# A change to a kernel

A Trainium2 kernel in Tile. Each change is traced through the code before it is run; then its result is given, and at the end why.

## The inputs

From the reference program:

~~~python
D_MODEL = 1024
BATCH = 1
SEQ = 1024
DEPTH = 1
RWKV_WIDTH = D_MODEL // 2
RWKV_HEAD = 64
RWKV_HEADS = RWKV_WIDTH // RWKV_HEAD
DECAY_RANK = 64
AAA_RANK = 64
GATE_RANK = 128
RWKV_SPLITS = (RWKV_WIDTH, 2 * RWKV_WIDTH, 3 * RWKV_WIDTH,
               3 * RWKV_WIDTH + DECAY_RANK, 3 * RWKV_WIDTH + DECAY_RANK + AAA_RANK)
N_RWKV_COLS = 3 * RWKV_WIDTH + DECAY_RANK + AAA_RANK + GATE_RANK
LNX_EPS = 64e-5
S5_WIDTH = D_MODEL // 2
S5_GROUP = 16
S5_GROUPS = S5_WIDTH // S5_GROUP
S5_STATE = 64
STEP_MIN = 1e-3
STEP_MAX = 1e-1
N_IN_COLS = N_RWKV_COLS + S5_WIDTH + 2 * D_MODEL
D_FF = 256 * ((8 * D_MODEL // 3 + 255) // 256)
CONV_WIDTH = 3
NORM_EPS = 1e-6
kernel_name = 'hybrid_rwkv7_s5_gated_merge_convffn'
~~~

The reference program's inputs, by name, type and shape:

~~~text
x: float32 [1, 1024, 1024]
norm_mix_pre: float32 [1, 1024]
norm_mix_post: float32 [1, 1024]
norm_ffn_pre: float32 [1, 1024]
norm_ffn_post: float32 [1, 1024]
w_in: float32 [1, 1024, 4352]
b_gate: float32 [1, 2048]
rwkv_shift_mu: float32 [1, 1792]
rwkv_w0: float32 [1, 512]
rwkv_w2: float32 [1, 64, 512]
rwkv_a0: float32 [1, 512]
rwkv_a2: float32 [1, 64, 512]
rwkv_g2: float32 [1, 128, 512]
rwkv_k_k: float32 [1, 512]
rwkv_k_a: float32 [1, 512]
rwkv_r_k: float32 [1, 8, 64]
rwkv_lnx_w: float32 [1, 512]
rwkv_lnx_b: float32 [1, 512]
s5_a_re: float32 [1, 32, 64]
s5_a_im: float32 [1, 32, 64]
s5_b_re: float32 [1, 32, 64, 16]
s5_b_im: float32 [1, 32, 64, 16]
s5_c_re: float32 [1, 32, 16, 64]
s5_c_im: float32 [1, 32, 16, 64]
s5_d: float32 [1, 512]
s5_log_step: float32 [1, 32]
s5_w_glu: float32 [1, 512, 512]
s5_b_glu: float32 [1, 512]
w_branch_rwkv: float32 [1, 512, 1024]
w_branch_s5: float32 [1, 512, 1024]
w_out: float32 [1, 1024, 1024]
ffn_w_up: float32 [1, 1024, 5632]
ffn_conv_w: float32 [1, 3, 5632]
ffn_conv_b: float32 [1, 5632]
ffn_w_down: float32 [1, 2816, 1024]
~~~

## The kernel

This version passes the check below. Parts that the changes do not touch are left out, as marked.

~~~python
import math
from contextlib import ExitStack
import numpy as np
import concourse.bass as bass
import concourse.tile as tile
from concourse import mybir
F32 = mybir.dt.float32
F32R = mybir.dt.float32r
I32 = mybir.dt.int32
AF = mybir.ActivationFunctionType
ALU = mybir.AluOpType
AX = mybir.AxisListType
PSUM = bass.MemoryType.PSUM
DRAM = bass.MemoryType.DRAM
D = 1024
T = 1024
NK = D // 128
NH = 8
HD = 64
FT = 22
# ... lines 21 to 26 stand in the diff
for _n, _c in (("g_mix_pre", 8), ("g_mix_post", 8), ("g_ffn_pre", 8), ("g_ffn_post", 8),
               ("b_gate", 16), ("mu", 14), ("w0", 4), ("a0", 4), ("k_k", 4), ("k_a", 4),
               ("r_k", 4), ("lnx_w", 4), ("lnx_b", 4), ("b_glu", 4),
               ("cw0", 44), ("cw1", 44), ("cw2", 44), ("cb", 44)):
    VEC[_n] = (_o, _c)
    _o += _c
# ... lines 33 to 39 stand in the diff
NCST = _o
def _constants():
    c = np.zeros((128, NCST), np.float32)
    def put(name, a):
        o, n = CST[name]
        c[:, o:o + n] = a
# ... lines 46 to 52 stand in the diff
    for lane in range(128):
        for i in range(8):
            x[lane, i, 4 * i + lane // 32] = 1
    put("xinit", x.reshape(128, 256))
    put("smask", np.broadcast_to((np.arange(512) % 64 != 0)[None, :], (128, 512)))
    return c
class Kern:
    def __init__(self, tc, a, out, dbg=None):
        self.tc, self.nc, self.a, self.out = tc, tc.nc, a, out
        self.dbg = dbg or {}
        self.n = 0
        tc.cur_priority += 1000000
    def dump(self, name, ap):
        if name in self.dbg:
            self.nc.sync.dma_start(self.dbg[name], ap)
    def nm(self, s):
        self.n += 1
        return f"{s}_{self.n}"
    def t4(self, shape):
        return self.s5p.tile(list(shape), F32, tag="T4", name=self.nm("t4"), bufs=NT4)
    def t2(self, dt=F32, shape=(128, 512)):
        return self.work.tile(list(shape), dt, tag="T2", name=self.nm("t2"))
    def ev(self, shape=(128, 512)):
        return self.evp.tile(list(shape), F32, tag="ev", name=self.nm("ev"))
    def mmp(self):
        return self.ps.tile([128, 1024], F32, tag="mm", name=self.nm("mm"), bufs=2)
    def gmp(self):
        if self.tail:
            self.flip = not self.flip
            return self.mmp()[:, 0:512] if self.flip else self.chp()
        return self.ps.tile([128, 512], F32, tag="gm", name=self.nm("gm"), bufs=self.ngm)
    def rp(self, shape=(128, 512)):
        return self.ps.tile(list(shape), F32, tag="rp", name=self.nm("rp"), bufs=2)
    def chp(self, par=None):
        tag = "ch" if par is None else f"ch{par}"
        return self.ps.tile([128, 512], F32, tag=tag, name=self.nm("ch"), bufs=2)
    def chk(self, bufs=2):
        return self.psx.tile([128, 1024], F32, tag="chk", name=self.nm("chk"), bufs=bufs)
    def chb(self):
        return self.psx.tile([128, 512], F32, tag="chb", name=self.nm("chb"), bufs=2)
    def vec(self, name, i):
        o, _ = VEC[name]
        return self.vecs[:, o + i:o + i + 1]
    def cst(self, name):
        o, n = CST[name]
        return self.csts[:, o:o + n]
    def rsqrt(self, x, n, tag):
        nc = self.nc
        V = nc.vector
        y = self.small.tile([128, n], F32, tag=tag + "y", name=self.nm("rsy"), bufs=2)
        h = self.small.tile([128, n], F32, tag=tag + "h", name=self.nm("rsh"), bufs=2)
        yi = y.bitcast(I32)
        V.tensor_scalar(yi, x.bitcast(I32), 1, None, ALU.logical_shift_right)
        V.tensor_scalar(yi, yi, -1.0, float(0x5F3759DF), ALU.mult, ALU.add)
        for _ in range(3):
            V.tensor_tensor(h, y, y, ALU.mult)
            V.scalar_tensor_tensor(h, h, -0.5, x, ALU.mult, ALU.mult)
            V.scalar_tensor_tensor(y, h, 1.5, y, ALU.add, ALU.mult)
        return y
    def load_w(self, *srcs):
        nc = self.nc
        wh, wl = [], []
        with self.tc.high_priority(HPW):
            for src in srcs:
                for o in range(0, src.shape[1], 512):
                    n = min(512, src.shape[1] - o)
                    h = self.wp.tile([128, 512], F32R, tag="wh", name=self.nm("wh"), bufs=NWH)
                    l = self.wp.tile([128, 512], F32R, tag="wl", name=self.nm("wl"), bufs=NWL)
                    f = self.wp.tile([128, 512], F32, tag="wf", name=self.nm("wf"), bufs=NWF)
                    nc.sync.dma_start(f[:, :n], src[:, o:o + n])
                    nc.scalar.copy(h[:, :n], f[:, :n])
                    nc.vector.tensor_tensor(l[:, :n], f[:, :n], h[:, :n].bitcast(F32), ALU.subtract)
                    wh.append(h)
                    wl.append(l)
        return wh, wl
    def mm3_steps(self, ps, w, wk, xh, xl):
        wh, wl = w
        n = len(xh)
        for k in range(n):
            j = wk + k
            self.open += (k == 0) - (k == n - 1)
            o = slice(j % 4 * 128, j % 4 * 128 + 128)
            a, b = wh[j // 4][:, o], wl[j // 4][:, o]
            mm = self.nc.tensor.matmul
            mm(ps, a, xh[k], start=k == 0, stop=False)
            mm(ps, a, xl[k], start=False, stop=False)
            mm(ps, b, xh[k], start=False, stop=k == n - 1)
            yield 0.68
    def mm3(self, *args):
        for _ in self.mm3_steps(*args):
# ... lines 143 to 178 left out
    def split(self, hi, lo, x, eng=None):
        self.nc.scalar.copy(hi, x)
# ... lines 181 to 189 left out
    def sumsq(self, ss, sq, first):
        for tb in range(4):
            self.nc.tensor.matmul(ss[:, tb:tb + 1], sq[:, tb * 128:(tb + 1) * 128], self.ones1,
                                  start=first and tb == 0, stop=True, skip_group_check=True)
# ... lines 194 to 203 left out
    def rstd(self, ss, eps, scale):
        v = self.small.tile([128, 4], F32, tag="rv", name=self.nm("rv"), bufs=2)
        self.nc.vector.tensor_scalar(v, ss[:, :4], scale, eps, ALU.mult, ALU.add)
        return self.rsqrt(v, 4, "nr")
    def spread(self, bc, y):
        for tb in range(4):
            self.nc.tensor.matmul(bc[:, tb * 128:(tb + 1) * 128], y[:, tb:tb + 1].to_broadcast([128, 128]),
                                  self.cst("ident"), start=tb == 0, stop=True, skip_group_check=True)
    def setup(self):
# ... lines 213 to 215 left out
        nc.gpsimd.dma_start(self.csts[:, 0:128], self.a["cst"][:, 0:128])
        nc.gpsimd.dma_start(self.vecs, self.a["vec"])
        nc.gpsimd.dma_start(self.csts[:, 128:NCST], self.a["cst"][:, 128:NCST])
# ... lines 219 to 238 left out
    def s5_setup(self):
        nc, V = self.nc, self.nc.vector
# ... lines 241 to 243 left out
        with self.tc.tile_pool(reuse_waits="tile", name="s5tmp", bufs=1) as pool:
# ... lines 245 to 268 left out
            def exp_parts(x):
# ... lines 270 to 279 left out
                for kk in (k1, k2):
                    i = sm(dt=I32)
                    V.tensor_scalar(i, kk, 127.0, 2.0 ** 23, ALU.add, ALU.mult)
# ... lines 283 to 297 left out
            C2 = float(np.round((TWO_PI - C1) * 2 ** 20) / 2 ** 20)
# ... lines 299 to 350 left out
            def halves(top, bot, name):
                y = c.tile([128, 32], F32, name=name)
                for (x, sg), sl in ((top, slice(0, 64)), (bot, slice(64, 128))):
                    V.tensor_scalar(y[sl], x[sl], float(sg), None, ALU.mult)
# ... lines 355 to 363 left out
            ar = c.tile([128, 9, 32], F32, name="s5ar")
            ai = c.tile([128, 9, 32], F32, name="s5ai")
            nc.gpsimd.memset(ar[:, 0, :], 1.0)
            nc.gpsimd.memset(ai[:, 0, :], 0.0)
            V.tensor_tensor(ar[:, 1, :], r, co, ALU.mult)
            V.tensor_tensor(ai[:, 1, :], r, si, ALU.mult)
            for w in (1, 2, 4):
                br = ar[:, w:w + 1, :].to_broadcast([128, w, 32])
                bi = ai[:, w:w + 1, :].to_broadcast([128, w, 32])
                xr_, xi_ = ar[:, 1:w + 1, :], ai[:, 1:w + 1, :]
# ... lines 374 to 377 left out
                V.tensor_tensor(ar[:, w + 1:2 * w + 1, :], t1, t2, ALU.subtract)
# ... lines 379 to 383 left out
            s["ar"], s["ai"] = ar, ai
            q1 = c.tile([128, 9, 32], F32, name="s5q1")
            q2 = c.tile([128, 9, 32], F32, name="s5q2")
            V.tensor_copy(q1[0:64], ar[0:64])
            V.tensor_scalar(q1[64:128], ai[64:128], -1.0, None, ALU.mult)
            V.tensor_scalar(q2[0:64], ai[0:64], -1.0, None, ALU.mult)
            V.tensor_scalar(q2[64:128], ar[64:128], -1.0, None, ALU.mult)
# ... lines 391 to 393 left out
    def s5_load(self, b):
        g8 = slice(b * 8, b * 8 + 8)
# ... lines 396 to 400 left out
    def s5_tables(self, b, d):
        nc, V, G, A = self.nc, self.nc.vector, self.nc.gpsimd, self.nc.scalar
        s, a = self.s5, self.a
        g8 = slice(b * 8, b * 8 + 8)
        mm = nc.tensor.matmul
        def bc_c(x):
            return x[:, g8].unsqueeze(2).to_broadcast([128, 8, 16])
        bre, bim, cre, cim = self.s5w[b]
        def small():
            return self.s5p.tile([128, 8, 16], F32, tag="sml", bufs=6, name=self.nm("sml"))
        def lin(out, x, p, y, q, op, eng):
            t1, t2 = small(), small()
# ... lines 413 to 415 left out
        bb, bw, bx = small(), small(), small()
# ... lines 417 to 421 left out
        for t, x, p in ((w, bw, s["ar"]), (wt, bx, s["ai"])):
            V.tensor_tensor(t.rearrange("p g j c -> p j g c"), x.unsqueeze(1).to_broadcast([128, 8, 8, 16]),
                            p[:, 0:8, g8].unsqueeze(3).to_broadcast([128, 8, 8, 16]), ALU.mult)
# ... lines 425 to 427 left out
        cb = self.s5p.tile([128, 8, 9, 16], F32, tag="cb", name=self.nm("cb"), bufs=2)
        def tab(eng, t, x, q, j0):
            eng.tensor_tensor(t[:, :, j0:9, :].rearrange("p g j c -> p j g c"), x.unsqueeze(1).to_broadcast([128, 9 - j0, 8, 16]),
                              q[:, j0:9, g8].unsqueeze(3).to_broadcast([128, 9 - j0, 8, 16]), ALU.mult)
# ... lines 432 to 435 left out
        tab(V, cb, cre, s["q2"], 1)
        tab(V, ct2, cim, s["q1"], 1)
        V.tensor_tensor(cb[:, :, 1:9, :], cb[:, :, 1:9, :], ct2[:, :, 1:9, :], ALU.subtract)
        yield 0, T_TAB if b else T_TAB0
        wT = self.s5p.tile([128, 8, 3, 64], F32, tag="wT", name=self.nm("wT"))
        ps = self.chk().rearrange("p (g n) -> p g n", n=128)
        for g in range(8):
            nc.tensor.transpose(ps[:, g], w[:, g], self.cst("ident"))
        A.copy(wT[:, :, 0:2, :], ps.rearrange("p g (a n) -> p g a n", n=64))
# ... lines 445 to 447 left out
        G.memset(kpad[:, :, 0:7, :], 0.0)
        ps = self.chk().rearrange("p (g n) -> p g n", n=128)
        for g in range(8):
            mm(ps[0:16, g], bb[:, g, :], ca[:, g, 0:8, :], start=g % 4 == 0, stop=True, skip_group_check=True)
        A.copy(kpad[:, :, 7:15, :], ps[0:16].rearrange("p g (j c) -> p g j c", c=16))
        dg = self.s5p.tile([16, 8, 16], F32, tag="dg", name=self.nm("dg"))
        o, _ = CST["ident"]
        V.tensor_tensor(dg, self.csts[0:16, o:o + 16].unsqueeze(1).to_broadcast([16, 8, 16]),
                        s["d"][:, g8].unsqueeze(2).to_broadcast([16, 8, 16]), ALU.mult)
        V.tensor_tensor(kpad[:, :, 7, :], kpad[:, :, 7, :], dg, ALU.add)
        toep = self.t4(shape=(128, 8, 8, 16))
        for i in range(8):
            nc.sync.dma_start(toep[16 * i:16 * i + 16], kpad[:, :, i:i + 8, :])
        cs, sn, ph = self.t4(shape=(128, 8, 128)), self.t4(shape=(128, 8, 128)), self.t4(shape=(128, 8, 128))
        nrow = self.cst("nrow").unsqueeze(1).to_broadcast([128, 8, 128])
        def bc_n(x):
            return x[:, g8].unsqueeze(2).to_broadcast([128, 8, 128])
        V.tensor_tensor(ph, nrow, bc_n(s["fh"]), ALU.mult)
        V.tensor_scalar(cs, ph, MAGIC, -MAGIC, ALU.add, ALU.add)
        V.tensor_tensor(ph, ph, cs, ALU.subtract)
        V.tensor_tensor(sn, nrow, bc_n(s["fl"]), ALU.mult)
        V.tensor_tensor(ph, ph, sn, ALU.add)
        V.tensor_scalar(cs, ph, MAGIC, -MAGIC, ALU.add, ALU.add)
        V.tensor_tensor(ph, ph, cs, ALU.subtract)
        A.activation(cs, ph, AF.Abs)
        A.activation(sn, ph, AF.Sin, scale=SIN_SCALE)
        A.activation(cs, cs, AF.Sin, bias=self.hpi, scale=-SIN_SCALE)
        d.update(ca=ca, cb=cb, cs=cs, sn=sn, toep=toep, wT=wT)
        yield 1.8, T_TRIG
    def s5_batch(self, b, d, ys):
        nc, V, G, A = self.nc, self.nc.vector, self.nc.gpsimd, self.nc.scalar
        s = self.s5
        mm = nc.tensor.matmul
        ca, cb, cs, sn, toep, wT = (d[n] for n in ("ca", "cb", "cs", "sn", "toep", "wT"))
        u8 = self.u8[b]
        z = self.t4(shape=(128, 8, 128))
        G.memset(z[:, :, 0:1], 0.0)
        rot = self.t4(shape=(128, 8, 128))
        yield 0, T_US
        p1, p2 = (self.chk().rearrange("p (g n) -> p g n", n=128) for _ in range(2))
        for p, o in ((p1, 0), (p2, 1)):
            for g in range(8):
                mm(p[:, g], wT[:, g, o:o + 2, :], u8[:, g, :], start=g % 4 == 0, stop=True, skip_group_check=True)
        r2 = self.t4(shape=(128, 8, 128))
        V.tensor_tensor(rot, p1, cs, ALU.mult)
        V.tensor_tensor(r2, p2, sn, ALU.mult)
        V.tensor_tensor(rot, rot, r2, ALU.add)
        for g in range(8):
            gg = b * 8 + g
            V.tensor_tensor_scan(z[:, g, 1:128], s["rho"][:, gg:gg + 1].to_broadcast([128, 127]),
                                 rot[:, g, 0:127], 0.0, ALU.mult, ALU.add)
        V.tensor_tensor(rot, z, sn, ALU.mult)
        V.tensor_tensor(z, z, cs, ALU.mult)
        y8 = self.t4(shape=(128, 8, 128))
        yield 3.6, T_SCAN
        ps = self.chk().rearrange("p (g n) -> p g n", n=128)
        for g in range(8):
            mm(ps[:, g], toep[:, g], u8[:, g, :], start=g % 4 == 0, stop=False, skip_group_check=True)
            mm(ps[:, g], ca[:, g, 1:9, :], z[:, g, :], start=False, stop=False, skip_group_check=True)
            mm(ps[:, g], cb[:, g, 1:9, :], rot[:, g, :], start=False, stop=True, skip_group_check=True)
        A.copy(y8, ps)
        nc.sync.dma_start(ys.rearrange("j c g n -> (j c) g n"), y8)
        yield 5.4, 0
    def rwkv_setup(self):
        nc = self.nc
        self.S = [self.rk.tile([128, 2, 64], F32, name=f"S{g}") for g in range(2)]
        for g in range(2):
            nc.gpsimd.memset(self.S[g], 0.0)
    def tg(self, tag, bufs, shape=(128, 512), dt=F32, pool=None):
        return (pool or self.rk).tile(list(shape), dt, tag=tag, name=self.nm(tag), bufs=bufs)
    def rwkv_tiles(self, d, g, th):
        d.update(g=g, th=th)
        pool = self.rk if g else self.rka
        d["ar"] = self.tg("ar", 1, (128, 2, 8, 128), pool=pool)
        d["bk"] = self.tg("bk", 1, (128, 2, 8, 128), pool=self.rka)
        d["gr"] = self.tg("gr", 1, (128, 2, 8, 2, 128), pool=pool)
        d["v"] = {}
        d["pt"] = self.tg("pt", 2, (128, 8, 2))
        d["md"] = self.dram.tile([2, 2, 16, 32, 32], F32, tag="md", name=self.nm("md"), bufs=3)
        d["bv"] = self.dram.tile([2, 128, 512], F32, tag="bv", name=self.nm("bv"), bufs=3)
    def rwkv_front(self, d, u):
        nc, V, G, A = self.nc, self.nc.vector, self.nc.gpsimd, self.nc.scalar
        mm = nc.tensor.matmul
# ... lines 531 to 537 stand in the diff
            return x.rearrange("p (c t) -> p c t", t=64)
        def ld(src):
            t = self.tg("ld", NLD)
            nc.sync.dma_start(t, src[:, o])
            return t
        k, tz, ta = (ld(x) for x in (self.RKV[4 + p], self.TZ[p], self.TA[p]))
        A.activation(kk, k, AF.Square, scale=self.vec("k_k", p))
        yield 0, T_LD
        st = self.rp((128, 4, 2))
        for tb in range(4):
            mm(st[:, tb], kk[:, tb * 128:(tb + 1) * 128], self.cst("ones_bd")[:, 0:128:64], start=tb == 0, stop=True,
               skip_group_check=True)
        sv = self.small.tile([128, 8], F32, tag="sv", name=self.nm("sv"), bufs=2)
        V.tensor_scalar(sv, st.rearrange("p a b -> p (a b)"), 1e-24, None, ALU.max)
        y = self.rsqrt(sv, 8, "pr")
        G.tensor_scalar(tz, tz, 1.0, 1.0, ALU.add, ALU.mult)
        V.tensor_tensor_scan(tz, self.cst("smask"), tz, 0.0, ALU.mult, ALU.add)
        G.memset(pe[:, :, 0:1], 1.0)
        A.activation(pe[:, :, 1:65], c64(tz), AF.Exp, scale=-0.5 * CDEC)
        A.activation(tz, tz, AF.Exp, scale=0.5 * CDEC)
        G.tensor_copy(d["pt"][:, :, u], pe[:, :, 64])
        r = ld(self.RKV[p])
        yield 0.9, T_KN, 1.5
        kb = self.rp()
        A.copy(c64(yb), y.unsqueeze(2).to_broadcast([128, 8, 64]))
# ... lines 563 to 590 stand in the diff
        V.tensor_tensor(r, pb, v, ALU.mult)
        nc.gpsimd.dma_start(d["bv"][u], r)
        d["v"][u] = v
        yield 0.55, 1.5
    def rwkv_nat(self, d):
        nc, A = self.nc, self.nc.scalar
        mm = nc.tensor.matmul
        ident = self.cst("ident")
# ... lines 599 to 605 stand in the diff
                ps = self.rp((128, 4, 128))
                for c in range(4):
                    nc.tensor.transpose(ps[:, c], d["bk"][:, u, 4 * q + c], ident)
                A.copy(d["bkn"][:, u, 4 * q:4 * q + 4], ps)
                yield 0.5, 0
                ps = self.rp((128, 4, 128))
                for c in range(4):
# ... lines 613 to 621 stand in the diff
        mt = self.tg("mt", 1, (128, 2, 1024), pool=self.rka)
        x = self.tg("x", 1, (128, 2, 8, 32), pool=self.rka)
        for rr in range(4):
            nc.gpsimd.dma_start(mt[32 * rr:32 * rr + 32], d["md"].rearrange("u b c q t -> (b c) u (q t)"))
        A.copy(x, self.cst("xinit").rearrange("p (s t) -> p s t", t=32).unsqueeze(1).to_broadcast([128, 2, 8, 32]))
        mt = mt.rearrange("p u (q t) -> p u q t", t=32)
        for q in range(31):
            ns, m = q // 4 + 1, 31 - q
            tm = self.tg("tm", 1, (128, 256), pool=self.rka)
            tv = tm[:, :2 * ns * m].rearrange("p (u s t) -> p u s t", t=m, u=2)
            V.tensor_tensor(tv, x[:, :, 0:ns, q:q + 1].to_broadcast([128, 2, ns, m]),
                            mt[:, :, q:q + 1, q + 1:32].to_broadcast([128, 2, ns, m]), ALU.mult)
            V.tensor_tensor(x[:, :, 0:ns, q + 1:32], x[:, :, 0:ns, q + 1:32], tv, ALU.add)
        xds = self.dram.tile([32, 2, 8, 4, 32], F32, tag="xd", name=self.nm("xd"), bufs=2)
        for rr in range(4):
# ... lines 637 to 670 stand in the diff
        mm = nc.tensor.matmul
# ... lines 672 to 709 stand in the diff
        o = slice(th * 512, th * 512 + 512)
        final = th == 1 and d["g"] == 1
        ts = []
        def factors(u):
            r = []
            for src in (d["bv"][u], self.TG[2 * d["g"] + u][:, o]):
                t = self.tg("ld", NLD)
                (G if final else nc.sync).dma_start(t, src)
                r.append(t)
            return r
        if final:
            ts = [factors(u) for u in range(2)]
        yn = d["yn"].rearrange("p c u h i -> p (c u h) i")
        mean = self.small.tile([128, 16], F32, tag="lm", name=self.nm("lm"), bufs=2)
        V.tensor_reduce(mean, yn, AX.X, ALU.add)
        V.tensor_scalar(mean, mean, 1.0 / 64, None, ALU.mult)
        V.tensor_tensor(yn, yn, mean.unsqueeze(2).to_broadcast([128, 16, 64]), ALU.subtract)
        var = self.small.tile([128, 16], F32, tag="lv", name=self.nm("lv"), bufs=2)
        for j in range(2):
            sq = self.tg("ld", NLD, (128, 8, 64))
            A.activation(sq, yn[:, 8 * j:8 * j + 8], AF.Square)
            V.tensor_reduce(var[:, 8 * j:8 * j + 8], sq, AX.X, ALU.add)
        V.tensor_scalar(var, var, 1.0 / 64, 64e-5, ALU.mult, ALU.add)
        y = self.rsqrt(var, 16, "or")
        V.tensor_tensor(yn, yn, y.unsqueeze(2).to_broadcast([128, 16, 64]), ALU.mult)
        yield 0, T_LN
        for u in range(2):
            p = 2 * d["g"] + u
            ps = self.rp((128, 4, 128))
            for c in range(4):
                nc.tensor.transpose(ps[:, c], d["yn"][:, c, u], self.cst("ident"))
            y1 = self.tg("ld", NLD)
            A.activation(y1, ps.rearrange("p c t -> p (c t)"), AF.Identity, bias=self.vec("lnx_b", p),
                         scale=self.vec("lnx_w", p))
            for t, op in zip(ts[u] if final else factors(u), (ALU.add, ALU.mult)):
                V.tensor_tensor(y1, y1, t, op)
            if final:
                self.br[p] = self.pair(1, p)
                self.split(*self.br[p], y1)
            else:
                nc.sync.dma_start(self.YR[p][:, o], y1)
            yield 0.5, 0
    def inproj(self, *jobs):
        ws = [self.load_w(self.a["w_in"][mt]) for mt, _ in jobs]
        for th in range(2):
            for w, (_, use) in zip(ws, jobs):
                ps = self.gmp()
                yield from self.mm3_steps(ps, w, 0, [h[0] for h in self.h[th]], [h[1] for h in self.h[th]])
                use(th, ps)
    def load_x(self, th, pool):
        xs = []
        for k in range(NK):
            x = pool.tile([128, 512], F32, name=self.nm("x"), tag="x", bufs=16)
            self.nc.sync.dma_start(x, self.a["x"][k * 128:k * 128 + 128, th * 512:th * 512 + 512])
            xs.append(x)
        return xs
    def norm(self, th, xs, pool):
        nc = self.nc
        ss = self.chk()[:, 0:512]
        yield 0, T_X
        for k in range(0, NK, 2):
            sq = [pool.tile([128, 512], F32, tag="sq", name=self.nm("sq"), bufs=4) for _ in range(2)]
            for i in range(2):
                nc.scalar.activation(sq[i], xs[k + i], AF.Square)
            nc.vector.tensor_tensor(sq[0], sq[0], sq[1], ALU.add)
            self.sumsq(ss, sq[0], k == 0)
            yield 0.9, 1.0
        bc = self.chk()[:, 0:512]
        self.spread(bc, self.rstd(ss, 1e-6, 1.0 / D))
        rbc = pool.tile([128, 512], F32, tag="rbc", name=self.nm("rbc"), bufs=1)
        nc.scalar.copy(rbc, bc)
        h = []
        for k in range(NK):
            nc.vector.scalar_tensor_tensor(xs[k], xs[k], self.vec("g_mix_pre", k), rbc, ALU.mult, ALU.mult)
            h.append(self.hsplit(xs[k], k, self.hp[th], eng=nc.gpsimd if k % 2 else nc.vector))
        self.h[th] = h
        yield 1.7, 5.0
    def shifted(self, ps, mt, th):
        V = self.nc.vector
        y = self.ev()
        mu = self.vec("mu", mt)
        self.nc.scalar.activation(y, ps, AF.Identity, scale=self.mu1[:, mt:mt + 1])
# ... lines 792 to 809 left out
    def lowrank(self, xs, js):
        nc = self.nc
        for j, hb, dst in js:
            w = self.load_w(self.a["w_lr"][j])
            for th in range(2):
                for p in range(4):
# ... lines 816 to 818 left out
                    if hb is None:
                        nc.scalar.copy(t, ps)
# ... lines 821 to 829 left out
    def mix_in(self):
        def mixed(a, b, n):
            for i, c in enumerate(a):
# ... lines 833 to 856 left out
    def s5_in(self, bs):
        w = [self.load_w(self.a["w_in"][14 + b]) for b in bs]
        for th in range(2):
            for b in bs:
# ... lines 861 to 863 left out
                self.nc.scalar.copy(y.rearrange("p i n -> p n i"), ps.rearrange("p (n j) -> p n j", j=8)[:, :, ::-1])
# ... lines 865 to 870 left out
    def pair(self, where, k):
        hp = self.hp[where]
# ... lines 873 to 879 left out
    def s5_split(self, hi, lo, y):
        r = [x.rearrange("p (n j) -> p n j", j=8) for x in (hi, lo)]
        self.nc.scalar.copy(r[0], y)
# ... lines 883 to 886 left out
        ps = self.gmp()
        yield from self.mm3_steps(ps, w, 0, [x[0] for x in xs], [x[1] for x in xs])
        t3 = t.rearrange("p (n j) -> p n j", j=8)
        nc.scalar.activation(t, ps, AF.Tanh, bias=self.hb["b_glu"][:, m:m + 1], scale=0.5)
# ... lines 891 to 896 left out
        ps = self.gmp()
        yield from self.mm3_steps(ps, w, 0, [b[0] for b in br], [b[1] for b in br])
        nc.vector.scalar_tensor_tensor(out, t, 1.0, ps, ALU.add, ALU.mult)
    def merge(self, mg):
# ... lines 901 to 903 left out
        for k in range(4):
            y = self.tg("ld", NLD)
# ... lines 906 to 909 left out
        def inputs():
            for b in range(4):
                y = self.s5_y(self.tg("ld", NLD, s8), b, 0)
# ... lines 913 to 946 left out
        def tile(m):
            self.br5[m] = self.slots("eb", m)
            yield from self.glu_tile(m, xs, self.et(), lambda: self.s5_y(self.et(s8), m, 1), self.br5[m])
# ... lines 950 to 986 left out
    def post_norm(self, src, y, th, gain, resid, store, squares=None):
        nc = self.nc
        o = slice(th * 512, th * 512 + 512)
# ... lines 990 to 1005 left out
        if squares is not None:
            yield 0, T_N2 if th else T_N5
            for i, x in enumerate(sq if th else sq[-1:]):
                self.sumsq(squares, x, i == 0)
                yield 0.5, T_N4
    def outproj_tile(self, th, m, mg, mx):
        nc, hp = self.nc, self.hp[th]
        w = self.load_w(self.a["w_out"][m])
        ps = self.gmp()
        yield from self.mm3_steps(ps, w, 0, [x[0] for x in mg], [x[1] for x in mg])
        y = hp.tile([128, 512], F32, tag=f"hl{m}", name=self.nm("mx"), bufs=1)
        nc.scalar.copy(y, ps)
# ... lines 1018 to 1057 left out
        V = self.nc.vector
# ... lines 1059 to 1071 left out
    def conv1(self, ps, i, th):
# ... lines 1073 to 1075 left out
        nc.scalar.activation(y, ps, AF.Identity, bias=self.vec("cb", i), scale=self.vec("cw2", i))
# ... lines 1077 to 1086 left out
        ps = self.gmp()
        yield from self.mm3_steps(ps, w, 0, [h[0] for h in self.h[th]], [h[1] for h in self.h[th]])
# ... lines 1089 to 1100 left out
    def fast_weights(self, i, a1):
        nc, V, hp = self.nc, self.nc.vector, self.hp[1]
        L, R = slice(0, 512), slice(512, 1024)
# ... lines 1104 to 1123 left out
    def product(self, ps, w, xs, first):
        (wh, wl), o = w
        mm = self.nc.tensor.matmul
        for k, (xh, xl) in enumerate(xs):
            c = slice(o + k * 128, o + k * 128 + 128)
            mm(ps, wh[:, c], xh, start=first and k == 0, stop=False, skip_group_check=True)
            mm(ps, wh[:, c], xl, start=False, stop=False, skip_group_check=True)
            mm(ps, wl[:, c], xh, start=False, stop=k == 3, skip_group_check=True)
    def fast_up(self, begun):
        V, A = self.nc.vector, self.nc.scalar
        b22 = self.h[1][4:8]
        xs = {3: b22, 4: self.T[3], 5: self.T[0], 6: self.T[1], 7: self.T[2]}
        def keep(n, i, ps):
            t = self.hp[1].tile([128, 512], F32, tag=f"h{'hl'[i % 2]}{n}", name=self.nm("p"), bufs=1)
            A.copy(t, ps)
            return t
        def conv2(z, i):
            y = self.upt("y", bufs=3)
            A.activation(y, z, AF.Identity, bias=self.vec("cb", i), scale=self.vec("cw2", i))
# ... lines 1143 to 1145 left out
        def finish(d):
            i = d["i"]
            self.product(d["b"], d["w"][4], xs[4], False)
            A.copy(d["val"][:, 0:512], d["b"])
# ... lines 1150 to 1154 left out
        def first(i, d):
            d["p1"] = keep(0, i, d["b"])
            V.tensor_tensor(d["gate"][:, 0:512], d["p1"], d["a"], ALU.add)
        def room(d):
            d["gate"], d["val"] = [self.upt(n, bufs=2) for n in ("zg", "zv")]
        def middle(i, d):
            d["c"] = self.mmp()[:, 0:512]
            self.product(d["b"], d["w"][6], xs[6], False)
            d["u2"] = keep(1, i, d["b"])
            self.product(d["c"], d["w"][5], xs[5], True)
            self.product(d["b"], d["w"][7], xs[7], False)
            u3 = keep(2, i, d["b"])
# ... lines 1167 to 1188 left out
    def begin(self, i, w):
        d = dict(i=i, w=w, a=self.chp(), b=self.rp())
# ... lines 1191 to 1193 left out
    def down(self, dq0, dqf, dqt, dqa, dqs, dqb):
        nc, V, A = self.nc, self.nc.vector, self.nc.scalar
        mm = nc.tensor.matmul
# ... lines 1197 to 1201 left out
        def cache(tag, g):
            n = len(groups[g])
            pool = {"A": dq0 if g < 4 else dqt, "T": dqt, "S": dqa, "B": dqa if g < 3 else dqb}[tag]
            return pool.tile([128, 512 * n], F32, tag=f"{tag}{g}", name=self.nm(tag), bufs=1)
        def a_(t, mh, kh, g):
            for q, k in enumerate(groups[g]):
                nc.sync.dma_start(t[:, q * 512:q * 512 + 512], self.a["w_down"][kh * HF + k][:, mh * 512:mh * 512 + 512])
            return t
        def b_(t, kh, th, g):
            for q, k in enumerate(groups[g]):
# ... lines 1212 to 1215 left out
        cA, cT, cS, cB = [[None] * ng for _ in range(4)]
# ... lines 1217 to 1231 left out
        def p1(g):
# ... lines 1233 to 1236 left out
        def p2(g):
            o = operands(g, a_(stage(g), 0, 1, g), b_(stage(g), 1, 0, g))
            cS[g] = a_(cache("S", g), 1, 0, g)
# ... lines 1240 to 1264 left out
        def step(op, q, m, ps, start, stop):
            (wh, wl), (xh, xl) = op
            c, x = slice(q * 512 + m * 128, q * 512 + m * 128 + 128), slice(q * 512, q * 512 + 512)
            mm(ps, wh[:, c], xh[:, x], start=start, stop=False, skip_group_check=True)
            mm(ps, wh[:, c], xl[:, x], start=False, stop=False, skip_group_check=True)
            mm(ps, wl[:, c], xh[:, x], start=False, stop=stop, skip_group_check=True)
        def bank(m):
            return self.ps.tile([128, 512], F32, tag=f"d{m}", name=self.nm("d"), bufs=1)
        def product(prep, ps, first, evict, between=lambda g: None):
            for g in range(ng):
# ... lines 1275 to 1279 left out
                for q, m in qm:
                    step(op, q, m, ps[m], first and g == 0 and q == 0, g == ng - 1 and q == n - 1)
                    if g == ng - 1 and q == n - 1:
                        evict(m)
# ... lines 1284 to 1308 left out
        f = [[None] * NK for _ in range(2)]
        b, x = [bank(m) for m in range(4)], [bank(4 + m) for m in range(4)]
        def keep1(m):
            f[0][m] = ft(f"p{m}")
            A.copy(f[0][m], b[m])
# ... lines 1314 to 1316 left out
        def keep2(m):
            f[1][m] = ft(f"q{m}")
            A.copy(f[1][m], b[m])
        def c22(m):
            y = f[1][4 + m] = ft(f"r{m}")
            A.copy(y, b[m])
            add(y, y, x[m])
        def c21(m):
            y = f[0][4 + m] = ft(f"s{m}")
            A.copy(y, b[m])
# ... lines 1327 to 1336 left out
        def middle(g):
# ... lines 1338 to 1342 left out
            elif g == 1:
# ... lines 1344 to 1346 left out
                A.copy(d["bc"], bc)
# ... lines 1348 to 1351 left out
        product(p1, b, True, keep1)
# ... lines 1353 to 1365 left out
    def build(self):
        tc, nc = self.tc, self.nc
        with tc.tile_pool(reuse_waits="tile", name="const", bufs=1) as self.const, tc.tile_pool(reuse_waits="tile", name="small", bufs=1) as self.small, \
# ... lines 1369 to 1382 left out
            psum = dict(bufs=1, space=PSUM)
            with tc.manual_schedule(engines={mybir.EngineType.PE}), \
                    tc.tile_pool(reuse_waits="tile", name="pad", bufs=1, side="right") as pad:
                self.nc.gpsimd.memset(pad.tile([128, 40], F32, name="pad"), 0.0)
                with tc.tile_pool(reuse_waits="tile", name="hp0", bufs=1, side="right") as hp0, \
                        tc.tile_pool(reuse_waits="tile", name="hp1", bufs=1, side="right") as hp1, ExitStack() as tops:
                    self.hp = (hp0, hp1)
                    with ExitStack() as low:
# ... lines 1391 to 1403 left out
                        self.y1, self.T = [None] * NK, [[] for _ in range(4)]
# ... lines 1405 to 1407 left out
                        for j, _ in enumerate(self.parts(self.first_units(1), 4)):
# ... lines 1409 to 1413 left out
                    with tc.tile_pool(reuse_waits="tile", name="upz", bufs=1) as upz, tc.tile_pool(reuse_waits="tile", name="ups", bufs=1) as ups, \
                            tc.tile_pool(reuse_waits="tile", name="upr", bufs=1) as upr, tc.tile_pool(reuse_waits="tile", name="upy", bufs=1) as upy:
                        self.up = dict(zg=upz, zv=upz, h0=upz, s=ups, h1=ups, l1=ups, h2=ups, l2=ups, r1=upr, r2=upr,
# ... lines 1417 to 1425 left out
    def parts(self, gen, n):
        for i, _ in enumerate(gen):
# ... lines 1428 to 1437 left out
    def front_half(self):
# ... lines 1439 to 1444 left out
        with tc.tile_pool(reuse_waits="tile", name="lxp", bufs=4) as self.lxp, tc.tile_pool(reuse_waits="tile", name="s5c", bufs=1) as self.s5c, \
# ... lines 1446 to 1449 left out
            with tc.tile_pool(reuse_waits="tile", name="xp", bufs=1) as xp:
                with tc.high_priority(HPN):
# ... lines 1452 to 1456 left out
                    for _ in self.norm(0, xs[0], xp):
# ... lines 1458 to 1464 left out
            with tc.tile_pool(reuse_waits="tile", name="s5p", bufs=1) as self.s5p:
                self.s5d = [{} for _ in range(4)]
# ... lines 1467 to 1471 left out
        with tc.tile_pool(reuse_waits="tile", name="rk", bufs=1) as self.rk, tc.tile_pool(reuse_waits="tile", name="evb", bufs=NEV) as self.evp, \
# ... lines 1473 to 1475 left out
            self.ds = [{} for _ in range(4)]
# ... lines 1477 to 1493 left out
    def prep_lane(self, u):
        for i, d in enumerate(self.ds):
# ... lines 1496 to 1506 left out
    def chain_lane(self, mg):
        for i, d in enumerate(self.ds):
# ... lines 1509 to 1527 left out
T_KN, T_BK, T_GR, T_INV, T_LV, T_CH, T_LN = 5.0, 9.0, 2.5, 44.0, 1.0, 0.8, 11.0
# ... lines 1529 to 1533 left out
NLD = 10
# ... lines 1535 to 1554 left out
_INS = ("x", "w_in", "vec", "cst", "w_lr", "w_glu", "w_br", "w_out", "w_up", "w_down",
        "s5_a", "s5_ls", "s5_b", "s5_c", "s5_d")
def _layout(i):
    i = {k: np.asarray(v) for k, v in i.items()}
    f = {k: v[0] for k, v in i.items()}
    p = np.arange(512).reshape(4, 8, 16).transpose(0, 2, 1).reshape(-1)
    q = np.arange(f["w_in"].shape[1])
# ... lines 1562 to 1565 left out
    def tiles(w):
        k, m = w.shape
        return np.ascontiguousarray(w.reshape(k // 128, 128, m // 128, 128).transpose(2, 1, 0, 3)).reshape(m // 128, 128, k)
    vec = {"g_mix_pre": f["norm_mix_pre"], "g_mix_post": f["norm_mix_post"], "g_ffn_pre": f["norm_ffn_pre"],
# ... lines 1570 to 1572 left out
           "cw0": f["ffn_conv_w"][0], "cw1": f["ffn_conv_w"][1], "cw2": f["ffn_conv_w"][2], "cb": f["ffn_conv_b"]}
    vec = np.concatenate([vec[n].reshape(-1, 128).T for n in VEC], axis=1)
    z = np.zeros((64, 512), np.float32)
    lr = np.stack([np.concatenate([f["rwkv_w2"], z]), np.concatenate([z, f["rwkv_a2"]]), f["rwkv_g2"]])
    def dup(*xs):
        return np.stack([np.concatenate([x, x]) for x in xs])
    return {
        "x": np.ascontiguousarray(f["x"].T), "w_in": tiles(f["w_in"]), "vec": np.ascontiguousarray(vec),
        "cst": _constants(), "w_lr": lr, "w_glu": tiles(f["s5_w_glu"]),
        "w_br": np.stack([tiles(f["w_branch_rwkv"]), tiles(f["w_branch_s5"])]), "w_out": tiles(f["w_out"]),
        "w_up": tiles(f["ffn_w_up"]), "w_down": np.ascontiguousarray(f["ffn_w_down"].reshape(FT, 128, D)),
        "s5_a": dup(f["s5_a_re"].T, f["s5_a_im"].T),
        "s5_ls": np.ascontiguousarray(np.broadcast_to(f["s5_log_step"][None], (128, 32))),
        "s5_b": dup(f["s5_b_re"].transpose(1, 0, 2), f["s5_b_im"].transpose(1, 0, 2)),
        "s5_c": dup(f["s5_c_re"].transpose(2, 0, 1), f["s5_c_im"].transpose(2, 0, 1)),
        "s5_d": np.ascontiguousarray(f["s5_d"].reshape(32, 16).T),
    }
def kernel(**inputs):
# ... lines 1591 to 1595 left out
    for name in _INS:
        a = np.ascontiguousarray(lay[name])
# ... lines 1598 to 1603 left out
    return np.ascontiguousarray(np.asarray(r.results[0]["out_0_dram"]).T).reshape(1, T, D)
~~~

## The check

Each version is built for the chip and then run in the instruction-level simulator with its race detector on. The run must end, and the outputs must be finite and agree with the reference within bounds. A version can fail by a data race, a semaphore race, a deadlock, NaN or inf, wrong values, a read of memory that it has not written, or a refusal by the build. The simulator fills memory that was never written with NaN and refuses most reads of bytes that still belong to an earlier tile. Tile gives a tile its slot at its first write; tiles of one tag take their slots in the order in which the code first writes them, while other ready work may be reordered; a deadlock over slots is found when the kernel is built. The race detector takes semaphore waits and drains, with what follows from them, as order. Queue order serves between TensorE's matmuls and transposes, except in the row-tile case below; on another engine it does not order a compute instruction's write after an earlier compute instruction's read, whatever the distance. It also counts as data races, when nothing orders them, two engines on one PSUM bank and 32-partition quadrant, reads included; two matmuls from different row tiles of one tiling mode into one bank and quadrant; and two Pool instructions in which different Q7 cores both read or both write the same 16 partitions, the cores being counted from each operand's start partition. A wait on an engine's compute instruction covers its earlier compute instructions. Most reads of SBUF or PSUM bytes last written under another tensor's name are refused, padding included.

## Change 1, to the kernel above

~~~diff
--- before.py
+++ after.py
@@ -21,6 +21,7 @@
 CDEC = math.exp(-0.5)
 MAGIC = 1.5 * 2.0 ** 23
 TWO_PI = 2.0 * math.pi
+HS = (slice(0, 64), slice(64, 128))
 SIN_SCALE = 6.2831845
 VEC = {}
 _o = 0
@@ -33,7 +34,7 @@
 NVEC = _o
 CST = {}
 _o = 0
-for _n, _c in (("ident", 128), ("gmask", 128), ("ones_bd", 128), ("nrow", 128),
+for _n, _c in (("ident", 128), ("gmask", 192), ("ones_bd", 128), ("nrow", 128),
                ("xinit", 256), ("smask", 512)):
     CST[_n] = (_o, _c)
     _o += _c
@@ -46,7 +47,8 @@
     p = np.arange(128)
     put("ident", np.eye(128))
     s, t = (p % 64)[:, None], (p % 64)[None, :]
-    put("gmask", np.where(p[None, :] < 64, s < t, s <= t))
+    g = np.where(p[None, :] < 64, s < t, s <= t)
+    put("gmask", np.concatenate([g, g[:, 0:64]], axis=1))
     put("ones_bd", (p[:, None] // 64) == (p[None, :] // 64))
     put("nrow", np.broadcast_to(p[None, :], (128, 128)))
     x = np.zeros((128, 8, 32))
@@ -531,7 +533,7 @@
         o = slice(d["th"] * 512, d["th"] * 512 + 512)
         p = 2 * d["g"] + u
         ar, bk = d["ar"][:, u], d["bk"][:, u]
-        ar0, ar1, bk0, bk1 = ar[:, :, 0:64], ar[:, :, 64:128], bk[:, :, 0:64], bk[:, :, 64:128]
+        ar0, ar1, bk0, bk1 = [[x[HS[h], :, HS[h ^ j]] for h in range(2)] for x in (ar, bk) for j in range(2)]
         gf = d["gr"][:, u].rearrange("p c h t -> p (c h t)")
         kk, yb, pe = gf[:, 0:512], gf[:, 512:1024], gf[:, 1024:1544].rearrange("p (c t) -> p c t", t=65)
         def c64(x):
@@ -563,28 +565,31 @@
         for tb in range(4):
             nc.tensor.transpose(kb[:, tb * 128:(tb + 1) * 128], yb[:, tb * 128:(tb + 1) * 128], self.cst("ident"))
         V.scalar_tensor_tensor(kk, k, self.vec("k_k", p), kb, ALU.mult, ALU.mult)
-        V.scalar_tensor_tensor(ar0, c64(kk), -1.0, pe[:, :, 0:64], ALU.mult, ALU.mult)
-        G.tensor_tensor(ar1, c64(r), pe[:, :, 1:65], ALU.mult)
+        for h, sl in enumerate(HS):
+            V.scalar_tensor_tensor(ar0[h], c64(kk)[sl], -1.0, pe[sl, :, 0:64], ALU.mult, ALU.mult)
+            G.tensor_tensor(ar1[h], c64(r)[sl], pe[sl, :, 1:65], ALU.mult)
         V.scalar_tensor_tensor(kk, ta, 1.0, kk, ALU.add, ALU.mult)
-        V.scalar_tensor_tensor(bk0, c64(kk), 0.5, c64(tz), ALU.mult, ALU.mult)
         G.tensor_scalar(ta, ta, self.ka_h[:, p:p + 1], self.ka_1[:, p:p + 1], ALU.mult, ALU.add)
         G.tensor_tensor(ta, ta, k, ALU.mult)
-        G.tensor_tensor(bk1, c64(ta), c64(tz), ALU.mult)
+        for h, sl in enumerate(HS):
+            V.scalar_tensor_tensor(bk0[h], c64(kk)[sl], 0.5, c64(tz)[sl], ALU.mult, ALU.mult)
+            G.tensor_tensor(bk1[h], c64(ta)[sl], c64(tz)[sl], ALU.mult)
         v = ld(self.RKV[8 + p])
         yield 0.5, T_BK
-        gm = self.cst("gmask").unsqueeze(1).to_broadcast([128, 4, 128])
+        gm = [self.cst("gmask")[:, x].unsqueeze(1).to_broadcast([128, 4, 128]) for x in (slice(0, 128), slice(64, 192))]
         for q in range(2):
             ps = [self.rp((128, 4, 128)) for h in range(2)]
             for c in range(4 * q, 4 * q + 4):
                 for h, sl in ((0, slice(0, 64)), (1, slice(64, 128))):
                     mm(ps[h][:, c % 4], bk[sl, c], ar[sl, c], start=c % 4 == 0, stop=True, skip_group_check=True)
             for h in range(2):
-                V.tensor_tensor(d["gr"][:, u, 4 * q:4 * q + 4, h], ps[h], gm, ALU.mult)
+                V.tensor_tensor(d["gr"][:, u, 4 * q:4 * q + 4, h], ps[h], gm[h], ALU.mult)
             yield 1.8, T_GR
-        g16 = d["gr"][:, u].rearrange("p c h t -> p (c h) t")
         for blk in range(2):
-            sl = slice(32 * blk, 32 * blk + 32)
-            nc.gpsimd.dma_start(d["md"][u, blk].rearrange("c q t -> q c t"), g16[sl, :, sl])
+            md = d["md"][u, blk].rearrange("(c h) q t -> h q c t", h=2)
+            for h in range(2):
+                sl = slice(64 * h + 32 * blk, 64 * h + 32 * blk + 32)
+                nc.gpsimd.dma_start(md[h], d["gr"][sl, u, :, h, sl])
         V.scalar_tensor_tensor(r, r, self.vec("r_k", p), ta, ALU.mult, ALU.mult)
         pb = self.rp()
         mm(pb, self.cst("ones_bd"), r, start=True, stop=True)
@@ -599,7 +604,6 @@
         o = slice(d["th"] * 512, d["th"] * 512 + 512)
         d["bkn"] = self.tg("bkn", 1, (128, 2, 8, 128))
         d["UV"] = self.tg("UV", 1, (128, 8, 2, 2, 64))
-        nc.gpsimd.memset(d["UV"][0:64], 0.0)
         for u in range(2):
             v = d["v"][u]
             for q in range(2):
@@ -613,9 +617,11 @@
                     b = 4 * q + c
                     if b == 0:
                         mm(ps[64:128, c], v[:, 0:64], ident, start=True, stop=True, skip_group_check=True)
+                        mm(ps[0:64, c], v[:, 448:512], ident, start=True, stop=True, skip_group_check=True)
                     else:
                         nc.tensor.transpose(ps[:, c], v[:, 64 * b - 64:64 * b + 64], ident)
-                A.copy(d["UV"][64:128, 4 * q:4 * q + 4, :, u], ps[64:128].rearrange("p c (h i) -> p c h i", i=64))
+                for h in range(2):
+                    A.copy(d["UV"][HS[1 - h], 4 * q:4 * q + 4, h, u], ps[HS[1 - h], :, HS[h]])
                 yield 0.5, 0.8
     def rwkv_inv(self, d):
         nc, V, A = self.nc, self.nc.vector, self.nc.scalar
@@ -637,34 +643,36 @@
             nc.gpsimd.dma_start(xds.rearrange("p u s r t -> p (u s) r t")[:, :, rr],
                                 x[32 * rr:32 * rr + 32].rearrange("p u s t -> p (u s) t"))
         for u in range(2):
-            xd = xds[:, u]
-            g16 = d["gr"][:, u].rearrange("p c h t -> p (c h) t")
             for blk in range(2):
-                sl = slice(32 * blk, 32 * blk + 32)
-                nc.gpsimd.dma_start(g16[sl, :, sl], xd[16 * blk:16 * blk + 16].rearrange("c s r t -> (s r) c t"))
+                xd = xds[16 * blk:16 * blk + 16, u].rearrange("(c h) s r t -> h (s r) c t", h=2)
+                for h in range(2):
+                    sl = slice(64 * h + 32 * blk, 64 * h + 32 * blk + 32)
+                    nc.gpsimd.dma_start(d["gr"][sl, u, :, h, sl], xd[h])
     def rwkv_level(self, d):
         A, V = self.nc.scalar, self.nc.vector
         mm = self.nc.tensor.matmul
-        g16 = [d["gr"][:, u].rearrange("p c h t -> p (c h) t") for u in range(2)]
+        gr = d["gr"]
         p0 = self.chk(1).rearrange("p (u c t) -> p u c t", u=2, t=32)
         p0, p1 = [p0[:, u] for u in range(2)], [self.chb().rearrange("p (c t) -> p c t", t=32) for u in range(2)]
-        xz = [self.tg("ld", NLD)[0:64].rearrange("p (c t) -> p c t", t=32) for u in range(2)]
-        for u in range(2):
-            V.transpose(xz[u][0:32], g16[u][0:32, :, 0:32])
+        xz = self.tg("ld", NLD).rearrange("p (u c t) -> p u c t", u=2, t=32)
+        top, bot = [[slice(64 * h + o, 64 * h + o + 32) for h in range(2)] for o in (0, 32)]
+        for h, sl in enumerate(top):
+            V.transpose(xz[sl].rearrange("p u c t -> p (u c) t"), gr[sl, :, :, h, sl].rearrange("p u c t -> p (u c) t"))
         yield 0, T_LT
-        steps = ((lambda u, c: mm(p1[u][32:64, c], g16[u][0:32, c, 32:64], xz[u][0:32, c], start=c == 0, stop=True,
-                                  skip_group_check=True),
-                  lambda u: A.copy(xz[u][32:64], p1[u][32:64])),
-                 (lambda u, c: mm(p0[u][0:32, c], xz[u][32:64, c], g16[u][32:64, c, 32:64], start=c == 0, stop=True,
-                                  skip_group_check=True),
-                  lambda u: A.copy(g16[u][0:32, :, 32:64], p0[u][0:32])))
+        kw = dict(stop=True, skip_group_check=True)
+        steps = ((lambda u, c, h: mm(p1[u][bot[h], c], gr[top[h], u, c, h, bot[h]], xz[top[h], u, c], start=c == 0, **kw),
+                  lambda u, h: A.copy(xz[bot[h], u], p1[u][bot[h], 0:8])),
+                 (lambda u, c, h: mm(p0[u][top[h], c], xz[bot[h], u, c], gr[bot[h], u, c, h, bot[h]], start=c == 0, **kw),
+                  lambda u, h: A.copy(gr[top[h], u, :, h, bot[h]], p0[u][top[h], 0:8])))
         for step, evict in steps:
             for u in range(2):
-                for c in range(16):
-                    step(u, c)
-                    if c % 8 == 7:
-                        yield 0.4, 0.3, 2.0
-                evict(u)
+                for c in range(8):
+                    for h in range(2):
+                        step(u, c, h)
+                    if c % 4 == 3:
+                        yield 0.3, 0.3, 2.0
+                for h in range(2):
+                    evict(u, h)
             yield 0, T_LV
     def rwkv_chain(self, d):
         nc, V, A = self.nc, self.nc.vector, self.nc.scalar
@@ -672,38 +680,56 @@
         S, pt, UV, gr, ar, bkn = self.S[d["g"]], d["pt"], d["UV"], d["gr"], d["ar"], d["bkn"]
         d["yn"] = self.tg("yn", 1, (128, 4, 2, 2, 64))
         kw = dict(stop=True, skip_group_check=True)
-        uh = [(u, h) for h in range(2) for u in range(2)]
+        uh = [(u, h, HS[h], HS[1 - h]) for u in range(2) for h in range(2)]
+        def banks():
+            t = self.chk(1).rearrange("p (b e u i) -> p b e u i", b=2, u=2, i=64)
+            return t[:, 0, 0], t[:, 1, 0], t[:, 1, 1]
+        def values(pg, c, u):
+            for _, h, sl, ot in uh[0:2]:
+                mm(pg[sl, u], gr[ot, u, c, h, sl], UV[ot, (c + h) % 8, h, u], start=u == 0, **kw)
+        def keep(pg):
+            t = self.small.tile([128, 2, 64], F32, tag="p1", name=self.nm("p1"), bufs=2)
+            A.copy(t, pg)
+            return t
+        _, pg, _ = banks()
+        for u in range(2):
+            values(pg, 0, u)
+        nxt = keep(pg)
+        yield 0.3, 0
         for c in range(8):
-            py = self.chk(1).rearrange("p (h n) -> p h n", h=2)[:, :, 0:128].rearrange("p h (u i) -> p h u i", i=64)
+            pa, pg, py = banks()
+            p1 = nxt
             cb = self.chb()
-            pu = cb[0:64, 0:256].rearrange("p (h u i) -> p h u i", u=2, i=64)
-            psn = cb[:, 256:384].rearrange("p (u i) -> p u i", i=64)
+            pu, psn = [cb[:, o:o + 128].rearrange("p (u i) -> p u i", i=64) for o in (0, 256)]
             for u in range(2):
-                for h in (1, 0):
-                    sl = slice(64 * h, 64 * h + 64)
-                    mm(py[:, h, u], ar[sl, u, c], S[sl, u], start=u == 0, **kw)
-            for u, h in uh:
-                mm(py[0:64, h, u], gr[:, u, c, h, 0:64], UV[:, c, h, u], start=False, **kw)
-            p1 = self.small.tile([64, 2, 2, 64], F32, tag="p1", name=self.nm("p1"), bufs=1)
-            A.copy(p1, py[0:64])
+                for _, h, sl, ot in uh[0:2]:
+                    mm(pa[sl, u], ar[sl, u, c, sl], S[sl, u], start=u == 0, **kw)
+                if c < 7:
+                    values(pg, c + 1, u)
+            V.tensor_tensor(p1, p1, pa, ALU.add)
+            if c < 7:
+                nxt = keep(pg)
             spt = self.small.tile([128, 2, 64], F32, tag="spt", name=self.nm("spt"), bufs=1)
             for u in range(2):
                 A.mul(spt[:, u], S[:, u], pt[:, c, u:u + 1])
-            yield 1.25, T_CH
-            for j, (u, h) in enumerate(uh):
-                mm(pu[:, h, u], gr[0:64, u, c, h, 0:64], p1[:, h, u], start=j == 0, **kw)
-            V.tensor_copy(UV[0:64, c], pu)
-            yield 0.5, T_CH
-            for u, h in uh:
-                mm(py[64:128, h, u], gr[:, u, c, h, 64:128], UV[:, c, h, u], start=False, **kw)
+            yield 0.45, T_CH
+            for u, h, sl, ot in uh:
+                mm(pu[sl, u], gr[sl, u, c, h, sl], p1[sl, u], start=u == 0, **kw)
+            for u, h, sl, ot in uh:
+                mm(py[ot, u], ar[sl, u, c, ot], S[sl, u], start=c == 7 and u == 0, **kw)
+            V.tensor_copy(UV[0:64, c, 0], pu[0:64])
+            A.copy(UV[64:128, (c + 1) % 8, 1], pu[64:128])
+            yield 0.45, T_CH
+            for u, h, sl, ot in uh:
+                mm(py[ot, u], gr[:, u, c, h, ot], UV[:, (c + h) % 8, h, u], start=False, **kw)
             o = 64 * (c % 2)
-            A.copy(d["yn"][o:o + 64, c // 2].rearrange("p u h i -> p h u i"), py[64:128])
-            for u, h in uh:
-                mm(psn[64 * h:64 * h + 64, u], bkn[:, u, c, 64 * h:64 * h + 64], UV[:, c, h, u],
-                   start=u == 0 and h == 1, **kw)
+            for h in range(2):
+                A.copy(d["yn"][o:o + 64, c // 2, :, h], py[HS[1 - h]])
+            for u, h, sl, ot in uh:
+                mm(psn[sl, u], bkn[:, u, c, sl], UV[:, (c + h) % 8, h, u], start=False, **kw)
             for u in range(2):
                 V.scalar_tensor_tensor(S[:, u], psn[:, u], pt[:, c, u:u + 1], spt[:, u], ALU.mult, ALU.add)
-            yield 0.9, T_CH
+            yield 0.65, T_CH
     def rwkv_out(self, d):
         th = d["th"]
         nc, V, G, A = self.nc, self.nc.vector, self.nc.gpsimd, self.nc.scalar
~~~

### Trace

1. Hunks in order.
- `HS` is a new global. `gmask` grows from 128 to 192 columns, which adds 256 bytes per partition in `csts`.
- `rwkv_front`: `ar0/ar1/bk0/bk1` become per-head lists, and the a and r (b and k) column halves swap for h=1. Two VectorE and two Pool instructions are each split into partition halves 0:64 and 64:128. There is a mask per head, and the `md` DMAs go per head.
- `rwkv_nat`: the `UV[0:64]` memset goes. One matmul is added for b=0, and the copies go per head.
- `rwkv_inv`: the write-back DMAs go per head.
- `rwkv_level`: one `xz` tile for both u, with head 1 on partitions 64:128.
- `rwkv_chain`: new bank layout (`pa`, `pg`, `py`), a look-ahead `p1` with bufs=2, `pu` over 128 partitions, `psn` with `start=False`.

2. Layout and mask. `HS[h ^ j]` gives h=0: a in columns 0:64, r in 64:128. For h=1 it gives r in 0:64, a in 64:128. `gm[1]` is gmask columns 64..191, so `s<=t` comes first and then `g[:,0:64]`, which is `s<t`. That matches r then a. For h=1 the rows are k then b, so the (b,a) block sits at [64:128, 64:128].

3. `md`: `"(c h) q t -> h q c t"` gives `md[h]` of [32,8,32]; the source `d["gr"][sl, u, :, h, sl]` is [32,8,32]. On the way back `xd[h]` is [(s r)=32, 8, 32], into the same kind of slice. With 16 lanes per blk and index 2c+h, both directions agree.

4. Does removing the memset leave unwritten `UV`? For b≥1, rows 0:64 of `ps[:, c]` hold chunk b-1 and rows 64:128 hold chunk b. Head 0 stores chunk b in `UV[64:128, b, 0]`; head 1 stores chunk b-1 in `UV[0:64, b, 1]`, i.e. chunk c at index (c+1)%8. For b=0, `mm(ps[0:64, c], v[:, 448:512], ident, ...)` puts chunk 7 at index 0. The other halves come from `V.tensor_copy(UV[0:64, c, 0], pu[0:64])` and `A.copy(UV[64:128, (c + 1) % 8, 1], ...)`, before the K=128 reads of that trip. Every row read has a writer.

5. `rwkv_level`. `xz` is 2×8×32=512 columns. The (u c) merge has strides 2048 and 256, and 8·256=2048, so it is uniform. Step one: h=0 rows 0:32 to output 32:64; h=1 rows 64:96 to 96:128. Step two: rows 32:64 to 0:32, and 96:128 to 64:96. Each bank quadrant sees a single row tile, and `start=c == 0` clears once in each. Start 96 is among the legal tile positions (0/32/64/96).

6. `rwkv_chain` flags. `banks()`: 2·4·2·64=1024; `pa` is in bank 0, `pg` and `py` in bank 1 at columns 0:128 and 128:256. Trip 0: `values(pg, 1, 0)` has start=True on both halves, clearing bank 1, and u=1 overwrites. `py` then starts with `c == 7 and u == 0` false, finds clear bits and overwrites, and the K=128 products add. A middle trip is the same. Trip 7 has no `values`, and `py` sets start itself at u=0 for each half. `psn` with start=False relies on `pu`, whose start at u=0 clears both halves of the `chb` bank. By the Trainium skill's PSUM page, a matmul without `first_mm` overwrites where the bit is clear. The sums are right.

7. Row tiles in bank 1. `pg[0:64]` (h=0) is fed by rows 64:128, and `py[0:64]` (h=1) by rows 64:128. `pg[64:128]` and `py[64:128]` both come from rows 0:64. In `pa` and `pu`, rows equal columns. The following products use all 128 rows, another mode. No two row tiles of one mode meet in a quadrant.

8. Slots. `p1` has two slots: the held one and `nxt`. The next `keep` takes the first after `pu` has read it. The prologue's `chk(1)` tile is filled and copied inside one segment. The scheduling in `chain_lane` is left out. Old p1 was 1024 bytes, new is 2×512. Only the 256 bytes of mask are added, and the total cannot be formed.

9. VectorE halves: in `V.scalar_tensor_tensor(ar0[h], c64(kk)[sl], -1.0, pe[sl, :, 0:64], ...)` both inputs start in one quadrant. `V.tensor_tensor(p1, p1, pa, ...)` has a single PSUM input. Moving `bk0` later does not matter, since `kk` is not rewritten between.

10. Pool halves: `G.tensor_tensor(ar1[h], c64(r)[sl], pe[sl, :, 1:65], ALU.mult)`. For h=1 every operand starts at partition 64. Counted from the operand's start, Q7 cores 0..3 serve 64:128: core 0 has 64..79. The next Pool instructions of this generator are `G.tensor_scalar(ta, ta, ...)` and `G.tensor_tensor(ta, ta, k, ...)` over all 128 partitions, where core 4 has 64..79. So core 0 and core 4 both read, and both write, partitions 64..79. Is there a wait between?

11. `G.tensor_scalar(ta, ...)` needs VectorE's `V.scalar_tensor_tensor(kk, ta, 1.0, kk, ...)` to have read `ta`. That instruction consumes `ta` and `kk`, not `ar1`, so its completion says nothing about the Pool product. No operand is shared between `ar1[1]` and the `ta` update: `ar`, `r`, `pe` against `ta`, `ka_h`, `ka_1`. Nothing in the dataflow asks for a wait. The GPSIMD page of the Trainium skill says consecutive Pool instructions are no barrier between cores: core 4, with no share in the h=1 product, goes on to `ta` while core 0 is still working.

12. Before the split these were full-width from partition 0, so each core kept its own 16 partitions. An overlap down to the bytes exists too: `G.tensor_copy(d["pt"][:, :, u], pe[:, :, 64])` reads `pe` column 64 with core 4 for 64..79, and `ar1[1]` reads that column with core 0. No printed consumer of `pt` sits between with a wait back to Pool. `bk1[1]` reads `ta` from its Pool producer, a true dependency that Tile tracks, so that pair should be waited on.

13. Forecast. Values, written bytes, PSUM flags and row tiles all close. The first fault to be met is the Pool product on partitions 64:128, in the first `rwkv_front`, beside full-width Pool instructions with no dependency between them. The check counts that as a data race. What remains uncertain is whether the builder adds an order of its own there, or whether the detector demands shared bytes.

Verdict before the run: it fails with a data race (chance of passing: 40 in 100).

### Result

The version passed the check. It also gave the right result on a Trainium2 chip.

## Why change 1 passed

A near version failed with a data race:

~~~text
PsumBankConflict: PSUM bank conflict (core 0): PE WRITE(chk_718_3572) and the earlier PE WRITE(chk_718_3572) both use PSUM bank 4, partitions 0-31, and nothing orders them: the earlier instruction is PE instruction #1519 and engine PE is only synchronized with PE instructions through #1502. PSUM collision: two Tensor Engine matmuls from different row tiles (stationary operands at SBUF partitions 0 and 64, tiling mode 64x64) write the same PSUM bank quadrant (partitions 0-63 and 0-63) without ordering. The PE array runs different row tiles of one tiling mode concurrently; on trn2 this is NRT error 1004 (PSUM_COLLISION) at 4 or more fp32 columns per matmul and silently wrong sums at 1-2 column [cut]
~~~

From that version to this one (the hunks that bear on the fault; 3 others are left out):

~~~diff
--- before.py
+++ after.py
@@ -682,17 +682,32 @@
         kw = dict(stop=True, skip_group_check=True)
         uh = [(u, h, HS[h], HS[1 - h]) for u in range(2) for h in range(2)]
+        def banks():
+            t = self.chk(1).rearrange("p (b e u i) -> p b e u i", b=2, u=2, i=64)
+            return t[:, 0, 0], t[:, 1, 0], t[:, 1, 1]
+        def values(pg, c, u):
+            for _, h, sl, ot in uh[0:2]:
+                mm(pg[sl, u], gr[ot, u, c, h, sl], UV[ot, (c + h) % 8, h, u], start=u == 0, **kw)
+        def keep(pg):
+            t = self.small.tile([128, 2, 64], F32, tag="p1", name=self.nm("p1"), bufs=2)
+            A.copy(t, pg)
+            return t
+        _, pg, _ = banks()
+        for u in range(2):
+            values(pg, 0, u)
+        nxt = keep(pg)
+        yield 0.3, 0
         for c in range(8):
-            slot = (c, (c + 1) % 8)
-            py = self.chk(1).rearrange("p (h n) -> p h n", h=2)[:, :, 0:128].rearrange("p h (u i) -> p h u i", i=64)
+            pa, pg, py = banks()
+            p1 = nxt
             cb = self.chb()
             pu, psn = [cb[:, o:o + 128].rearrange("p (u i) -> p u i", i=64) for o in (0, 256)]
             for u in range(2):
                 for _, h, sl, ot in uh[0:2]:
-                    mm(py[sl, h, u], ar[sl, u, c, sl], S[sl, u], start=u == 0, **kw)
-                for _, h, sl, ot in uh[0:2]:
-                    mm(py[sl, h, u], gr[ot, u, c, h, sl], UV[ot, slot[h], h, u], start=False, **kw)
-            p1 = self.small.tile([128, 2, 64], F32, tag="p1", name=self.nm("p1"), bufs=1)
-            for h, sl in enumerate(HS):
-                A.copy(p1[sl], py[sl, h])
+                    mm(pa[sl, u], ar[sl, u, c, sl], S[sl, u], start=u == 0, **kw)
+                if c < 7:
+                    values(pg, c + 1, u)
+            V.tensor_tensor(p1, p1, pa, ALU.add)
+            if c < 7:
+                nxt = keep(pg)
             spt = self.small.tile([128, 2, 64], F32, tag="spt", name=self.nm("spt"), bufs=1)
             for u in range(2):
@@ -702,15 +717,15 @@
                 mm(pu[sl, u], gr[sl, u, c, h, sl], p1[sl, u], start=u == 0, **kw)
             for u, h, sl, ot in uh:
-                mm(py[ot, h, u], ar[sl, u, c, ot], S[sl, u], start=u == 0, **kw)
-            V.tensor_copy(UV[0:64, slot[0], 0], pu[0:64])
-            A.copy(UV[64:128, slot[1], 1], pu[64:128])
+                mm(py[ot, u], ar[sl, u, c, ot], S[sl, u], start=c == 7 and u == 0, **kw)
+            V.tensor_copy(UV[0:64, c, 0], pu[0:64])
+            A.copy(UV[64:128, (c + 1) % 8, 1], pu[64:128])
             yield 0.45, T_CH
             for u, h, sl, ot in uh:
-                mm(py[ot, h, u], gr[:, u, c, h, ot], UV[:, slot[h], h, u], start=False, **kw)
+                mm(py[ot, u], gr[:, u, c, h, ot], UV[:, (c + h) % 8, h, u], start=False, **kw)
             o = 64 * (c % 2)
             for h in range(2):
-                A.copy(d["yn"][o:o + 64, c // 2, :, h], py[HS[1 - h], h])
+                A.copy(d["yn"][o:o + 64, c // 2, :, h], py[HS[1 - h]])
             for u, h, sl, ot in uh:
-                mm(psn[sl, u], bkn[:, u, c, sl], UV[:, slot[h], h, u], start=False, **kw)
+                mm(psn[sl, u], bkn[:, u, c, sl], UV[:, (c + h) % 8, h, u], start=False, **kw)
             for u in range(2):
                 V.scalar_tensor_tensor(S[:, u], psn[:, u], pt[:, c, u:u + 1], spt[:, u], ALU.mult, ALU.add)
~~~

The place most easily broken is the PSUM bank shared by `pg` and `py`. With `b=2, e, u=2, i=64`, `banks()` puts `pa` in one bank and `pg` and `py` in the other.

`values` writes `pg[sl, u]` from `gr[ot, ...]`; later `py[ot, u]` comes from `ar[sl, ...]`. Partitions 0:64 of that bank therefore take 64-row products from rows 64:128 only, and 64:128 from rows 0:64 only. `pa[sl, u]`, alone in its bank, takes rows `sl`. No quadrant sees two row tiles of one mode.

The near version wrote `py[sl, h, u]` first from `ar[sl, ...]`, then from `gr[ot, ...]`: for h=0, rows 0 and 64 into partitions 0-63 of one bank. The message names those row tiles, mode 64x64 and quadrants; of the printed lines only these two fit it. Adding the parts with `V.tensor_tensor(p1, p1, pa, ALU.add)` replaces accumulation across row tiles. The rule stands in the message and on the PSUM page: queue order does not serve across row tiles of one tiling mode that write one PSUM bank and quadrant.

The kernel before the change was protected by one bank per h, fed from rows `sl` in 64-row products; its `gr[:, ...]` products used all 128 rows.

Flags hold too: `values` clears the bank through trip 6, and `start=c == 7 and u == 0` does so in trip 7.

The trace in hindsight. Step 7 closed the real risk correctly. Steps 10 to 13 then set the forecast on Pool. Step 13's "The check counts that as a data race" agrees with the check's wording, which asks for two cores on the same 16 partitions and not for shared bytes. The false step is the inference beside it: from step 11's finding that `ar1[1]` and the `ta` update share no operand, step 13 took it that nothing orders them. The hazard on the GPSIMD page is a read of bytes that another core wrote in the preceding instruction. By that narrower test the new half-width pair is the `ta` product read by `bk1[1]`, a true dependency, as step 12 said.

Step 12's other pair, the `pt` copy and `ar1[1]`, only reads `pe` column 64 in common; no printed line shows a wait between them. Both named pairs are in the passing version and were not reported. By the check's wording such pairs count unless something orders them, so the pass points to an order that no printed line shows. The real two-core hazard is not disproved by this pass.

To carry over. When heads are packed into partition halves, list for every PSUM bank and quadrant the row tile of each matmul that writes it, and keep one row tile there per tiling mode unless a wait or an explicit drain orders the two. For Pool instructions split at partition 64, look for a wait between the half that starts at 64 and the full-width Pool instructions beside it, whether or not they share bytes; a missing operand dependency alone does not show that no wait is there.
